# Two transformer blocks with mixed attention, convolutions and feed-forward layers

A Trainium2 kernel in Tile, and a series of changes to it. Each change is traced through the code, then its result is given.

The kernel carries 512 tokens of width 1024 through two blocks, with the residual in four `X` tiles of 128 tokens. Most operands of a projection are split into a rounded high part and a remainder, and three matmuls (high by high, and the two cross products) accumulate in one PSUM bank. Most weights pass through the tags `wst`, `whi` and `wlo` with four slots each, and phase-local tiles live in pools that are opened and closed in turn. Python generators such as `gates_left`, `fill` and `scores` are stepped by hand, so that projections, convolution taps and attention are issued interleaved. Tile derives the semaphores from the order in which the code issues reads and writes, so each read must be issued after the write that it depends on.

## The inputs

The reference program's inputs, by name, type and shape:

~~~text
x: float32 [1, 512, 1024]
norm_mix_pre: float32 [1, 1024]
norm_mix_post: float32 [1, 1024]
norm_ffn_pre: float32 [1, 1024]
norm_ffn_post: float32 [1, 1024]
w_in: float32 [1, 1024, 6440]
gla_w_alpha2: float32 [1, 16, 512]
gla_b_alpha: float32 [1, 512]
gla_norm_g: float32 [1, 256]
nsa_cmp_pe_k: float32 [1, 32, 64]
nsa_cmp_w1_k: float32 [1, 2048, 64]
nsa_cmp_w2_k: float32 [1, 64, 64]
nsa_cmp_pe_v: float32 [1, 32, 64]
nsa_cmp_w1_v: float32 [1, 2048, 64]
nsa_cmp_w2_v: float32 [1, 64, 64]
w_proj_gla: float32 [1, 1024, 1024]
w_proj_nsa: float32 [1, 512, 1024]
w_out: float32 [1, 1024, 1024]
w_ffn_gate: float32 [1, 1024, 2816]
w_ffn_up: float32 [1, 1024, 2816]
w_ffn_down: float32 [1, 2816, 1024]
g_attn_2: float32 [1, 1024]
w_in_2: float32 [1, 1024, 2816]
w_conv_a_2: float32 [1, 3, 256]
w_conv_b_2: float32 [1, 31, 256]
b_conv_b_2: float32 [1, 256]
ln_b_g_2: float32 [1, 256]
ln_b_b_2: float32 [1, 256]
w_out_2: float32 [1, 1024, 1024]
g_ffn_2: float32 [1, 1024]
w_ff1_2: float32 [1, 1024, 4096]
w_ff2_2: float32 [1, 4096, 1024]
g_final_2: float32 [1024]
~~~

## The kernel

This version passes the check below. Parts that the changes do not touch are left out, as marked.

~~~python
from contextlib import ExitStack
import concourse.bass as bass
import concourse.tile as tile
from concourse import mybir
from concourse._compat import with_exitstack
F32 = mybir.dt.float32
F32R = mybir.dt.float32r
BF16 = mybir.dt.bfloat16
I32 = mybir.dt.int32
AF = mybir.ActivationFunctionType
OP = mybir.AluOpType
AX = mybir.AxisListType
PSUM = bass.MemoryType.PSUM
BIG = 1.0e30
SBIG = 2.0 ** 100
@with_exitstack
def kernel_body(
    ctx: ExitStack,
    tc: tile.TileContext,
    x: bass.AP,
    norm_mix_pre: bass.AP,
    norm_mix_post: bass.AP,
# ... lines 23 to 40 left out
    g_attn_2: bass.AP,
    w_in_2: bass.AP,
    w_conv_a_2: bass.AP,
    w_conv_b_2: bass.AP,
# ... lines 45 to 49 left out
    w_ff1_2: bass.AP,
    w_ff2_2: bass.AP,
    g_final_2: bass.AP,
    out: bass.AP,
):
    nc = tc.nc
    V, A, P = nc.vector, nc.scalar, nc.gpsimd
    mm = nc.tensor.matmul
    RMS_EPS, LN_EPS = 1e-6, 1e-5
# ... lines 59 to 62 left out
    w_ffn_gate, w_ffn_up, w_ffn_down = w_ffn_gate[0], w_ffn_up[0], w_ffn_down[0]
    w_in_2, w_out_2, w_ff1_2, w_ff2_2 = w_in_2[0], w_out_2[0], w_ff1_2[0], w_ff2_2[0]
    H0, H1 = slice(0, 512), slice(512, 1024)
    HALF = (H0, H1)
    base = ctx.enter_context(tc.tile_pool(name="base", bufs=1))
    psum = ctx.enter_context(tc.tile_pool(name="psum", bufs=1, space=PSUM))
    BANKS = dict(mm=3, s=2, pt=2, o=1)
    def ps(tag="mm", name="ps"):
        return psum.tile([128, 512], F32, name=name, tag=tag, bufs=BANKS[tag])
    def load_x(t):
        xt = base.tile([128, 1024], F32, name="xt", tag=f"x{t}")
        nc.sync.dma_start(xt, x[t * 128:(t + 1) * 128, :])
        return xt
    def gain(src):
        g = base.tile([128, 1024], F32, name="gain", tag="gain", bufs=2)
        nc.sync.dma_start(g, src.to_broadcast([128, 1024]))
        return g
    X = [load_x(0)]
    g_pre = gain(norm_mix_pre)
    X.append(load_x(1))
    ident = base.tile([128, 128], F32, name="ident")
    P.memset(ident, 0.0)
    P.affine_select(out=ident, in_=ident, compare_op=OP.not_equal, fill=1.0, base=0,
                    pattern=[[-1, 128]], channel_multiplier=1)
    zero = base.tile([128, 512], BF16, name="zero", tag="wst", bufs=4)
    V.memset(zero, 0.0)
    warm = ps("s", "warm")
    for _ in range(16):
        mm(warm, zero[:, 0:128], zero, start=True, stop=True)
    nhalf = base.tile([128, 4], F32, name="nhalf")
    P.memset(nhalf, -0.5)
    def split_w(st, shape, pair=None):
        hi, lo = pair or (base.tile(shape, F32R, name="whi", tag="whi", bufs=4),
                          base.tile(shape, F32R, name="wlo", tag="wlo", bufs=4))
        A.copy(hi, st)
        lo_eng[0].tensor_tensor(out=lo, in0=st, in1=hi.bitcast(F32), op=OP.subtract)
        return hi, lo
    lo_eng = [V]
    def stage(shape):
        return base.tile(shape, F32, name="wst", tag="wst", bufs=4)
    def load(w, k0, kt, c0, n, step=1, pair=None):
        st = stage([128, kt, n])
        if step == 1:
            nc.sync.dma_start(st, w[k0 * 128:(k0 + kt) * 128, c0:c0 + n].rearrange("(k p) c -> p k c", p=128))
        else:
            for i in range(kt):
                k = k0 + i * step
                nc.sync.dma_start(st[:, i], w[k * 128:(k + 1) * 128, c0:c0 + n])
        return split_w(st, [128, kt, n], pair)
    def load_cols(w, c0, kt=8, n=128, pair=None):
        return load(w, 0, kt, c0, n, pair=pair)
    def split_psum(hi, lo, src, scale=None):
        if scale is None:
            A.copy(hi, src)
            V.tensor_tensor(lo, src, hi.bitcast(F32), OP.subtract)
        else:
            A.activation(hi, src, AF.Copy, scale=scale)
            V.scalar_tensor_tensor(lo, src, scale, hi.bitcast(F32), OP.mult, OP.subtract)
    def proj_T(acc, w, hT, cols=slice(0, 128), ts=slice(0, 512)):
        wh, wl = w
        xh, xl = hT
        nk = wh.shape[1]
        for k in range(nk):
            mm(acc[:, ts], wh[:, k, cols], xh[:, k, ts], start=k == 0, stop=False)
            mm(acc[:, ts], wh[:, k, cols], xl[:, k, ts], start=False, stop=False)
            mm(acc[:, ts], wl[:, k, cols], xh[:, k, ts], start=False, stop=k == nk - 1)
    def steps(gen, n=1):
        for _ in range(n):
            next(gen, None)
    def k_steps(acc, w, hT):
        for k in range(8):
            mm(acc, w[0][:, k], hT[0][:, k], start=k == 0, stop=False)
            mm(acc, w[0][:, k], hT[1][:, k], start=False, stop=False)
            mm(acc, w[1][:, k], hT[0][:, k], start=False, stop=k == 7)
            yield
    def first_tiles(tiles, ahead=()):
        accs, ws = [], list(ahead)
        for i, (w, c0, tag) in enumerate(tiles):
            accs.append(ps(tag))
            if i >= len(ahead):
                ws.append(load_cols(w, c0))
            proj_T(accs[i], ws[i], hT, ts=slice(0, 256))
            if i in (0, 2):
                flush()
        for acc, w in zip(accs, ws):
            proj_T(acc, w, hT, ts=slice(256, 512))
        return accs
    def nat_mm(aT, acc, t, chunks, mid=lambda: None, cols=slice(None)):
        s = slice(t * 128, (t + 1) * 128)
        seq = [(k, j, w) for ks, w in chunks for j, k in enumerate(ks)]
        for i, (k, j, (wh, wl)) in enumerate(seq):
            ah, al = aT(k)
            mm(acc, ah[:, s], wh[:, j, cols], start=i == 0, stop=False)
            mm(acc, ah[:, s], wl[:, j, cols], start=False, stop=False)
            mm(acc, al[:, s], wh[:, j, cols], start=False, stop=i == len(seq) - 1)
            if i == 1:
                mid()
    def nat_steps(aT, acc, t, chunks):
        s = slice(t * 128, (t + 1) * 128)
        seq = [(k, j, w) for ks, w in chunks for j, k in enumerate(ks)]
        for i, (k, j, (wh, wl)) in enumerate(seq):
            ah, al = aT(k)
            mm(acc, ah[:, s], wh[:, j, :], start=i == 0, stop=False)
            mm(acc, ah[:, s], wl[:, j, :], start=False, stop=False)
            mm(acc, al[:, s], wh[:, j, :], start=False, stop=i == len(seq) - 1)
            yield
    def half_steps(aT, w, ks, fin, half):
        chunks = [(ks[i:i + 2], load(w, ks[i], 2, half * 512, 512, step=ks[i + 1] - ks[i]))
                  for i in range(0, len(ks), 2)]
        for t in range(4):
            acc = ps("mm", "nat")
            yield from nat_steps(aT, acc, t, chunks)
            fin(t, half, acc)
    def natural(aT, w, ks, fin, c0=0, parts=None):
        for half in range(2):
            nat_half(aT, w, ks, fin, half, c0, parts)
    def nat_half(aT, w, ks, fin, half, c0=0, parts=None):
        chunks = []
        for i in range(0, len(ks), 2):
            kk = ks[i:i + 2]
            chunks.append((kk, load(w, kk[0], len(kk), c0 + half * 512, 512, step=max(kk[-1] - kk[0], 1))))
        for t in range(4):
            if t == 3 and half and parts:
                for q in (slice(0, 256), slice(256, 512)):
                    acc = ps("mm", "nat")
                    nat_mm(aT, acc[:, q], t, chunks, cols=q)
                    parts(t, q, acc[:, q])
                return
            acc = ps("mm", "nat")
            nat_mm(aT, acc, t, chunks, lambda: flush(2))
            fin(t, half, acc)
    def small(name, n=1, bufs=12):
        return base.tile([128, n], F32, name=name, tag=f"small{n}", bufs=bufs)
    def half_sq(src, half, st):
        sq = small("sq")
        A.activation(ps("o", "junk"), src, AF.Square, scale=1.0 / 32, accum_out=sq)
        if half == 0:
            P.tensor_scalar(sq, sq, RMS_EPS, None, op0=OP.add)
        st[half] = sq
    def rstd2(st):
        r = small("rstd")
        P.tensor_tensor(out=r, in0=st[0], in1=st[1], op=OP.add)
        P.tensor_tensor(out=r, in0=r, in1=nhalf[:, :1], op=OP.pow)
        return r
    def rstd_of(ss, n, eps):
        r = small("rs", n)
        P.tensor_scalar(r, ss, eps, None, op0=OP.add)
        P.tensor_tensor(out=r, in0=r, in1=nhalf[:, :n], op=OP.pow)
        return r
    def new_hT():
        return (base.tile([128, 8, 512], F32R, name="hTh", tag="hTh"),
                base.tile([128, 8, 512], F32R, name="hTl", tag="hTl"))
    def norm_T(t, g, hT):
        xn = base.tile([128, 1024], F32, name="xn", tag="xn", bufs=2)
        st = {}
        for h in range(2):
            half_sq(X[t][:, HALF[h]], h, st)
        r = rstd2(st)
        for h in range(2):
            V.scalar_tensor_tensor(xn[:, HALF[h]], X[t][:, HALF[h]], r, g[:, HALF[h]], OP.mult, OP.mult)
        def to_hT():
            for h in range(2):
                tp = ps("pt", "tp").rearrange("p (k t) -> p k t", k=4)
                for k in range(4):
                    nc.tensor.transpose(tp[:, k, :], xn[:, (h * 4 + k) * 128:(h * 4 + k + 1) * 128], ident)
                s = (slice(None), slice(h * 4, h * 4 + 4), slice(t * 128, (t + 1) * 128))
                split_psum(hT[0][s], hT[1][s], tp)
        pending.append(to_hT)
    pending = []
    def flush(least=1):
        if len(pending) >= least:
            pending.pop(0)()
    def table(name):
        tc.keep_in_program_order(A.preload_act_table_set(name))
    OFF = dict(gq=0, gk=512, gv=1024, gr=2048, ga=3072, nq=3088, kc=3600, vc=3728, ks=3856,
               vs=3984, kw=4112, vw=4240, gate=4368, mg=4392, mn=5416)
    hT = new_hT()
    def hT_k(k):
        return hT[0][:, k], hT[1][:, k]
    def pool(name):
        p = tc.tile_pool(name=name, bufs=1)
        b = p.__enter__()
        def mk(name, dt=F32, shape=(128, 512), tag=None, bufs=1):
            return b.tile(list(shape), dt, name=name, tag=tag or name, bufs=bufs)
        return p, mk
    def close(p):
        p.__exit__(None, None, None)
    p1, to = pool("p1")
    VS = to("VS", F32R, (128, 4, 2, 2, 2, 64))
    VF = to("VF", shape=(128, 4, 64))
# ... lines 253 to 256 left out
    KC = to("KC", F32R, (128, 2, 2, 32))
    VCB = [to(f"vcb{g}", F32R, (128, 4, 2, 64)) for g in range(2)]
# ... lines 259 to 261 left out
    NM = 296
# ... lines 263 to 271 left out
    def products(t):
        acc = ps("mm" if t < 3 else "s")
        nat_mm(hT_k, acc[:, 0:NM], t, wm)
        src = acc[:, 0:256].rearrange("p (b g d) -> p b g d", b=2, g=2)
        V.tensor_copy(misc[:, t, :], acc[:, 256:NM])
        split_psum(VS[:, t, :, :, 0, :], VS[:, t, :, :, 1, :], src)
        if t == 3:
            A.copy(VF.rearrange("p a d -> p (a d)"), acc[:, 0:256])
# ... lines 280 to 305 left out
    vG = [base.tile([128, 1024], F32, name="vG", tag="gain" if t < 2 else "xn", bufs=2) for t in range(4)]
    def fin_v(t, half, acc):
        A.copy(vG[t][:, HALF[half]], acc)
# ... lines 309 to 342 left out
    def v4(z):
        return z.rearrange("p (c u t) -> p c u t", u=2, t=64)
    def gla_head(hd):
# ... lines 346 to 379 left out
        AT = ATt[hd % 2]
# ... lines 381 to 383 left out
        S = None
# ... lines 385 to 387 left out
        for p in range(4):
# ... lines 389 to 395 left out
            if p < 3:
                U = ps("o", "U")
# ... lines 398 to 403 left out
                S = Sn
# ... lines 405 to 427 left out
    def compress_in(nm):
# ... lines 429 to 445 left out
        A.activation(th, hp[0:64, 0:64], AF.Tanh, scale=0.5)
        V.scalar_tensor_tensor(th, th, 1.0, hp[0:64, 0:64], OP.add, OP.mult)
        V.tensor_scalar(th, th, 0.5, None, op0=OP.mult)
        compressed[nm] = th
    compressed = {}
    def compress_k():
        yield from compress_in("k")
        hid_k = compressed["k"]
        pk = ps("s", "pk")
        mm(pk[:, 0:64], w2k.rearrange("e a d -> e (a d)"), hid_k, start=True, stop=True)
        split_psum(KC[:, :, 0, :], KC[:, :, 1, :], pk[:, 0:64].rearrange("p (g n) -> p g n", g=2))
    def compress_v():
        yield from compress_in("v")
        hid_v = compressed["v"]
        for g in range(2):
            hr = tg("hr", shape=(64, 4, 32), bufs=2)
            V.tensor_copy(hr, hid_v[:, None, g * 32:(g + 1) * 32].to_broadcast([64, 4, 32]))
            pv = ps("s", "pv")
            mm(pv[:, 0:64], hr.rearrange("p a n -> p (a n)"), w2v, start=True, stop=True)
            for a in range(4):
                split_psum(VCB[g][:, a, 0, :], VCB[g][:, a, 1, :], pv[:, 0:64], scale=blk[:, a:a + 1])
    rGs = {}
    comp = iter(())
    for hd in range(4):
        rGs[hd] = r_proj(hd)
        for _ in comp:
            pass
        gla_head(hd)
        comp = compress_k() if hd == 1 else compress_v() if hd == 2 else iter(())
        next(comp, None)
    close(pg)
    pn, tn = pool("p1n")
    negd = tn("negd")
    P.iota(negd, pattern=[[1, 512]], base=-384, channel_multiplier=-1, allow_small_or_imprecise_dtypes=True)
    P.affine_select(out=negd, in_=negd, compare_op=OP.is_ge, fill=-BIG, base=384,
                    pattern=[[-1, 512]], channel_multiplier=1)
    PCT = [(tn(f"PCh{g}", F32R), tn(f"PCl{g}", F32R)) for g in range(2)]
    KH = {(br, g): tn(f"KH{br}{g}", F32R) for br in "sw" for g in range(2)}
    KL = {(br, g): tn(f"KL{br}{g}", F32R) for br in "sw" for g in range(2)}
    QSp = [base.tile([128, 2, 512], F32R, name="QSp", tag=f"x{i}") for i in range(4)]
    QS = [QSp[h // 2][:, h % 2] for h in range(8)]
    for i in range(4):
        acc = ps()
        proj_T(acc, load_cols(w_in, OFF["nq"] + i * 128), hT)
        for u in range(2):
            s, o = slice(u * 64, u * 64 + 64), slice(64 - u * 64, 128 - u * 64)
            q = QS[2 * i + u]
            A.activation(q[s], acc[s], AF.Copy, scale=0.125)
            V.scalar_tensor_tensor(q[o], acc[s], 0.125, q[s].bitcast(F32), OP.mult, OP.subtract)
    def nsa_keys(br, nm):
        acc = ps()
        w = load_cols(w_in, OFF[nm])
        for k in range(8):
            for i, (a, b) in enumerate(((0, 0), (0, 1), (1, 0))):
                mm(acc, w[a][:, k], hT[b][:, k], start=k + i == 0, stop=k == 7 and i == 2)
                yield
        for g in range(2):
            s = slice(g * 64, g * 64 + 64)
            kh, kl = KH[br, g], KL[br, g]
            for u in range(2):
# ... lines 506 to 552 left out
    def pv_evac(o, dst, tmp):
        A.copy(tmp, o[64:128])
        V.tensor_tensor(dst, o[0:64], tmp, OP.add)
# ... lines 556 to 582 left out
    def nsa_values(h, bi):
        g = h // 4
        tt = weights.pop((h, bi))
        parts = []
        def products():
            b, rhs = parts.pop(0)
            if b == 3:
                if bi == 0:
                    o[0] = ps("o", "o")
                    lhs = VCB[g][:, h % 4].rearrange("p a d -> p (a d)")
                    mm(o[0], lhs, PCT[g][0], start=True, stop=False)
                    mm(o[0], lhs, PCT[g][1], start=False, stop=False)
                mm(o[0][0:64, b * 128:512], VF[:, 2 * bi + g, :], rhs[0], start=False, stop=False)
                return
            lhs = VS[:, b, bi, g].rearrange("p a d -> p (a d)")
            for i in range(2):
                mm(o[0][:, b * 128:512], lhs, rhs[i][:, 0:512 - 128 * b], start=False,
                   stop=bi == 1 and b == 0 and i == 1)
        for b in (3, 2, 1, 0):
            n = 512 - 128 * b
            pt = ps("pt", "pt")
            for j in range(b, 4):
                nc.tensor.transpose(pt[:, (j - b) * 128:(j - b + 1) * 128],
                                    tt[j][:, b * 128:(b + 1) * 128], ident)
            if b < 3:
                ph = tS("PTh", F32R, bufs=2)
                pl = tS("PTl", F32R, bufs=2)
                split_psum(ph[:, 0:n], pl[:, 0:n], pt[:, 0:n])
                parts.append((b, (ph, pl)))
            else:
                pf = tS("PTf", shape=(128, 128), bufs=2)
                A.copy(pf, pt[:, 0:n])
                parts.append((b, (pf,)))
            yield
            if b < 3:
                products()
            yield
        products()
        if bi:
            i, u = h // 2, h % 2
            pv_evac(o[0], oN[u * 64:u * 64 + 64, i], tS("pvt", shape=(64, 512)))
        yield
    bias, o, weights = [None], [None], {}
    def merge_gates():
        for nm in MERGE.split():
            m = len(SG) if nm == "mg" else len(SN)
            if nm == "mg":
                dst = SGp[m // 2][:, m % 2]
            else:
                if m % 2 == 0:
                    SNp.append(base.tile([128, 2, 512], F32, name="SNp", tag=f"x{m // 2}"))
                dst = SNp[-1][:, m % 2]
            (SG if nm == "mg" else SN).append(dst)
            acc = ps()
            w = load_cols(w_in, OFF[nm] + m * 128)
            yield from k_steps(acc, w, hT)
            A.activation(dst, acc, AF.Tanh, scale=0.5)
    SG, SN, SNp = [], [], []
    MERGE = "mg mg mg mn mn mg mg mn mn mg mg mn mn mg mn mn"
    gates_left = merge_gates()
    units = [(h, bi) for h in range(8) for bi in range(2)]
    steps(nsa_scores(0, 0), 5)
    for i, u in enumerate(units):
        scores = nsa_scores(*units[i + 1]) if i < 15 else iter(())
        values = nsa_values(*u)
        for j in range(4):
            steps(values)
            steps(scores)
            steps(gates_left)
            if not (j==0 and i>=6):
                steps(gates_left)
            steps(values)
        steps(values)
        steps(scores)
    steps(gates_left, 999)
    close(pS)
    close(pn)
    p4, t4 = pool("p1m")
    ON = (t4("ONh", F32R, (128, 4, 512)), t4("ONl", F32R, (128, 4, 512)))
    for i in range(4):
        A.copy(ON[0][:, i], oN[:, i])
        V.tensor_tensor(ON[1][:, i], oN[:, i], ON[0][:, i].bitcast(F32), OP.subtract)
    OG = new_hT()
    for c in range(4):
        w = load_cols(w_proj_nsa, c * 256, kt=4, n=256)
        for u in range(2):
            m = 2 * c + u
            acc = ps()
            proj_T(acc, w, ON, cols=slice(u * 128, (u + 1) * 128))
            V.scalar_tensor_tensor(SN[m], SN[m], 1.0, acc, OP.add, OP.mult)
            tp = ps("pt", "tp")
            for p in range(4):
                nc.tensor.transpose(tp[:, p * 128:(p + 1) * 128], vG[p][:, m * 128:(m + 1) * 128], ident)
            split_psum(OG[0][:, m], OG[1][:, m], tp, scale=gng[:, u:u + 1])
    MXh, MXl = [], []
    for m in range(8):
        acc = ps()
        proj_T(acc, load_cols(w_proj_gla, m * 128), OG)
        V.scalar_tensor_tensor(SG[m], SG[m], 1.0, acc, OP.add, OP.mult)
        V.scalar_tensor_tensor(SG[m], SG[m], 0.5, SN[m], OP.mult, OP.add)
        mh, ml = t4(f"MXh{m}", F32R), t4(f"MXl{m}", F32R)
        A.activation(mh, SG[m], AF.Copy, scale=0.5)
        V.scalar_tensor_tensor(ml, SG[m], 0.5, mh.bitcast(F32), OP.mult, OP.subtract)
        MXh.append(mh)
        MXl.append(ml)
    def post_norm_T(t, half, src, f, g, g_next, hT, st, eng):
        half_sq(src, half, st)
        eng.tensor_tensor(out=f[half], in0=src, in1=g[:, HALF[half]], op=OP.mult)
        if half:
            r = rstd2(st)
            for h in range(2):
                V.scalar_tensor_tensor(X[t][:, HALF[h]], f[h], r, X[t][:, HALF[h]], OP.mult, OP.add)
            norm_T(t, g_next, hT)
    g_post = gain(norm_mix_post)
    FX = [to("FX", shape=(128, 2, 512), tag=f"SGp{t}") for t in range(4)]
    X = [load_x(t) for t in range(4)]
    hT = new_hT()
    g_ffn1 = gain(norm_ffn_pre)
    stat = [{} for _ in range(4)]
    def fin_mix(t, half, acc):
        post_norm_T(t, half, acc, [FX[t][:, 0], FX[t][:, 1]], g_post, g_ffn1, hT, stat[t], V)
    natural(lambda k: (MXh[k], MXl[k]), w_out, list(range(8)), fin_mix)
    close(p4)
    close(p1)
    pc, tc3 = pool("pc")
    pf, tf = pool("pf")
    early = [tf(f"early{i}", F32R, (128, 8, 128)) for i in range(4)]
    p2, t2 = pool("p2")
    identb = tc3("identb", BF16, (128, 128))
    V.tensor_copy(identb, ident)
    smask = tc3("smask", BF16, (128, 128))
    P.memset(smask, 0.0)
    P.affine_select(out=smask, in_=smask, compare_op=OP.is_gt, fill=-SBIG, base=0,
                    pattern=[[-1, 128]], channel_multiplier=1)
    cwa = tc3("cwa", shape=(128, 2, 3))
    cwb = tc3("cwb", shape=(128, 2, 31))
    def conv_weights():
        for src, dst, k in ((w_conv_a_2, cwa, 3), (w_conv_b_2, cwb, 31)):
            cn = t2("cn", shape=(k, 256))
            nc.sync.dma_start(cn, src[0])
            for a in range(2):
                pt = ps("pt", "cwt")
                nc.tensor.transpose(pt[:, 0:k], cn[:, a * 128:(a + 1) * 128], ident[0:k, 0:k])
                A.copy(dst[:, a, :], pt[:, 0:k])
    cvec = tc3("cvec", shape=(128, 3, 2))
    for i, src in enumerate((b_conv_b_2, ln_b_g_2, ln_b_b_2)):
        nc.sync.dma_start(cvec[:, i], src.rearrange("o (a p) -> p (o a)", p=128))
    FA = [t2(f"FA{t}", shape=(128, 1024)) for t in range(4)]
    g_post = gain(norm_ffn_post)
    g_next = None
    stat = [{} for _ in range(4)]
    groups = [list(range(0, 6)), list(range(6, 14)), list(range(14, 22))]
    for gi, js in enumerate(groups):
        act = {}
        if gi == 0:
            acc = first_tiles([(w, j * 128, "s" if j else "mm") for j in range(2) for w in (w_ffn_gate, w_ffn_up)])
        for j in js:
            if gi == 0 and j < 2:
                ag, au = acc[2 * j], acc[2 * j + 1]
            else:
                ag, au = ps(), ps()
                proj_T(ag, load_cols(w_ffn_gate, j * 128), hT)
                proj_T(au, load_cols(w_ffn_up, j * 128), hT)
            if j == 8:
                conv_weights()
            sg = t2("sg", bufs=3)
            A.activation(sg, ag, AF.Silu)
            V.tensor_tensor(sg, sg, au, OP.mult)
            ah, al = t2("ah", F32R, bufs=10), t2("al", F32R, bufs=10)
            A.copy(ah, sg)
            V.tensor_tensor(al, sg, ah.bitcast(F32), OP.subtract)
            act[j] = (ah, al)
        last = gi == len(groups) - 1
        if last:
            hT = new_hT()
            g_next = gain(g_attn_2)
            ahead = [load_cols(w_in_2, c0, pair=early[i:i + 2]) for i, c0 in ((0, 1280), (2, 1792))]
        def fin_ffn(t, half, acc, gi=gi, last=last):
            f = FA[t][:, HALF[half]]
            if gi == 0:
                A.copy(f, acc)
            else:
                V.tensor_tensor(f, f, acc, OP.add)
            if last:
                post_norm_T(t, half, f, [FA[t][:, H0], FA[t][:, H1]], g_post, g_next, hT, stat[t],
                            V if half else P)
        natural(lambda k, act=act: act[k], w_ffn_down, js, fin_ffn)
    close(p2)
    p3, t3 = pool("p3")
    Y4 = [tf(f"Y{i}", F32R, (128, 2, 512), tag=f"early{i}") for i in range(4)]
    YH = [Y4[k // 2][:, k % 2] if k < 4 else t3(f"YH{k}", F32R) for k in range(8)]
    YL = [Y4[2 + k // 2][:, k % 2] if k < 4 else t3(f"YL{k}", F32R) for k in range(8)]
    QF, KF = {}, {}
    VB = [base.tile([128, 8, 2, 64], F32R, name="VB", tag="gain" if t < 2 else "xn", bufs=2) for t in range(4)]
    VB3 = t3("VB3", shape=(128, 8, 64))
    def tile_steps(accs, c0):
        accs.append(ps())
        yield from k_steps(accs[-1], load_cols(w_in_2, c0), hT)
    def pair_qk(i, accs):
        QF[i], KF[i] = t3("QF", bufs=2), t3("KF", bufs=2)
        A.activation(QF[i], accs[0], AF.Copy, scale=0.125)
        A.copy(KF[i], accs[1])
    def pair_steps(i):
        accs = []
        yield from tile_steps(accs, 1280 + i * 128)
        QF[i] = t3("QF", bufs=2)
        A.activation(QF[i], accs[0], AF.Copy, scale=0.125)
        yield from tile_steps(accs, 1792 + i * 128)
        KF[i] = t3("KF", bufs=2)
        A.copy(KF[i], accs[1])
    def v_steps():
        chunks = [([k, k + 1], load(w_in_2, k, 2, 2304, 512)) for k in range(0, 8, 2)]
        for t in range(4):
            acc = ps()
            yield from nat_steps(hT_k, acc, t, chunks)
            src = acc.rearrange("p (h d) -> p h d", h=8)
            split_psum(VB[t][:, :, 0, :], VB[t][:, :, 1, :], src)
            if t == 3:
                A.copy(VB3, src)
    def sb_scores(h):
        i, u = h // 2, h % 2
        r = slice(u * 64, u * 64 + 64)
        sticks[h] = []
        for j in range(4):
            n = 128 * (j + 1)
            z = ps("s", "z")
            mm(z[:, 0:n], QF[i][r, j * 128:(j + 1) * 128], KF[i][r, 0:n], start=True, stop=False)
            mm(z[:, n - 128:n], identb, smask, start=False, stop=True)
            e = t3("sbe", bufs=3)
            L = t3("sbL", bufs=2)
            p = t3(f"sbP{j}", shape=(128, n), bufs=2)
            A.activation(e[:, 0:n], z[:, 0:n], AF.Abs)
            A.activation(e[:, 0:n], e[:, 0:n], AF.Exp, scale=-1.0)
            A.activation(e[:, 0:n], e[:, 0:n], AF.Ln, bias=1.0)
            V.scalar_tensor_tensor(L[:, 0:n], z[:, 0:n], 0.0, e[:, 0:n], OP.min, OP.subtract)
            V.tensor_tensor_scan(e[:, 0:n - 1][:, ::-1], z[:, 1:n][:, ::-1], L[:, 0:n - 1][:, ::-1], SBIG,
                                 OP.add, OP.subtract)
            P.memset(p[:, n - 1:n], 0.0)
            A.activation(p[:, 0:n - 1], e[:, 0:n - 1], AF.Exp, scale=-1.0)
            sticks[h].append(p)
            yield
# ... lines 824 to 829 left out
        def products(b, ph, pl):
            if b == 3:
                mm(o[0:64, 384:512], VB3[:, h, :], ph, start=False, stop=False)
                return
            lhs = VB[b][:, h].rearrange("p a d -> p (a d)")
            mm(o[:, b * 128:512], lhs, ph[:, 0:512 - 128 * b], start=b == 0, stop=False)
            if b:
                mm(o[:, b * 128:512], lhs, pl[:, 0:512 - 128 * b], start=False, stop=False)
# ... lines 838 to 866 left out
    def split_y(k, src):
        A.copy(YH[k], src)
        V.tensor_tensor(YL[k], src, YH[k].bitcast(F32), OP.subtract)
    cb = [t3(f"cb{a}") for a in range(2)]
    G = [t3(f"G{a}", shape=(128, 544)) for a in range(2)]
    def log_sigmoid(dst, src, e):
        A.activation(e, src, AF.Abs)
        A.activation(e, e, AF.Exp, scale=-1.0)
        A.activation(e, e, AF.Ln, bias=1.0)
        V.scalar_tensor_tensor(dst, src, 0.0, e, OP.min, OP.subtract)
    def sigmoid(src):
        th = t3("gth")
        log_sigmoid(th, src, th)
        A.activation(th, th, AF.Exp)
        return th
    def glu_steps(a):
        accs = []
        yield from tile_steps(accs, 1024 + a * 128)
        yield from tile_steps(accs, 768 + a * 128)
        glu(a, accs)
    def glu(a, accs):
        ag, av = accs
        P.memset(G[a][:, 0:32], 0.0)
        th = sigmoid(ag)
        V.tensor_tensor(G[a][:, 32:544], th, av, OP.mult)
        ready.add(a)
    def conv_b(a, k):
        src = G[a][:, 2 + k:514 + k]
        if k == 0:
            V.tensor_scalar(cb[a], src, cwb[:, a, 0:1], cvec[:, 0, a:a + 1], op0=OP.mult, op1=OP.add)
        else:
            V.scalar_tensor_tensor(cb[a], src, cwb[:, a, k:k + 1], cb[a], OP.mult, OP.add)
    def ln_steps():
        ln = []
        for t in range(4):
            pt = ps("pt", "lt")
            for a in range(2):
                nc.tensor.transpose(pt[:, a * 128:(a + 1) * 128], cb[a][:, t * 128:(t + 1) * 128], ident)
            st = t3("lst", bufs=2, shape=(128, 6))
            mv = t3("lmv", bufs=2, shape=(128, 2))
            V.bn_stats(out=st, in_=pt[:, 0:256])
            V.bn_aggr(out=mv, in_=st)
            rs = rstd_of(mv[:, 1:2], 1, LN_EPS)
            ln.append(G[t // 2][:, t % 2 * 256:t % 2 * 256 + 256])
            V.tensor_scalar(ln[t], pt[:, 0:256], mv[:, 0:1], rs, op0=OP.subtract, op1=OP.mult)
            yield
        for a in range(2):
            yn = ps("s", "yn")
            for t in range(4):
                nc.tensor.transpose(yn[:, t * 128:(t + 1) * 128], ln[t][:, a * 128:(a + 1) * 128], ident)
            y = t3("lny", tag="gac")
            A.activation(y, yn, AF.Identity, scale=cvec[:, 1, a:a + 1], bias=cvec[:, 2, a:a + 1])
            th = sigmoid(y)
            V.tensor_tensor(th, th, y, OP.mult)
            split_y(2 + a, th)
            yield
    def gate_steps(a):
        accs = []
        for c0 in (256, 512, 0):
            yield from tile_steps(accs, c0 + a * 128)
        pc, ph, pb = accs
        c = t3("gac")
        m = t3("gam", shape=(128, 544))
        P.memset(m[:, 0:32], 0.0)
        A.copy(c, pc)
        V.tensor_tensor(m[:, 32:544], c, ph, OP.mult)
        V.tensor_scalar(c, m[:, 30:542], cwa[:, a, 0:1], None, op0=OP.mult)
        V.scalar_tensor_tensor(c, m[:, 31:543], cwa[:, a, 1:2], c, OP.mult, OP.add)
        V.scalar_tensor_tensor(c, m[:, 32:544], cwa[:, a, 2:3], c, OP.mult, OP.add)
        V.tensor_tensor(c, c, pb, OP.mult)
        split_y(a, c)
    def fin_add(t, half, acc):
        V.tensor_tensor(X[t][:, HALF[half]], X[t][:, HALF[half]], acc, OP.add)
    ready = set()
    taps = [(a, k) for a in range(2) for k in range(31)]
    def conv_taps(n):
        for _ in range(n):
            if taps and taps[0][0] in ready:
                conv_b(*taps.pop(0))
    def yT(k):
        return YH[k], YL[k]
    accs = first_tiles([(w_in_2, 1280, "mm"), (w_in_2, 1792, "mm"), (w_in_2, 1024, "mm"), (w_in_2, 768, "s")], ahead)
    pair_qk(0, accs[:2])
    table("natural_log_exp_and_others")
    glu(0, accs[2:])
    def sequence(*gens):
        for g in gens:
            yield from g
    fill = sequence(v_steps(), pair_steps(1), glu_steps(1), pair_steps(2), pair_steps(3), gate_steps(0),
                    gate_steps(1), half_steps(yT, w_out_2, [4, 5, 0, 1], fin_add, 0))
    scores = sb_scores(0)
    for j in range(4):
        steps(scores)
        steps(fill, 8)
        conv_taps(3)
    norm_b = ln_steps()
    for h in range(8):
        scores = sb_scores(h + 1) if h < 7 else iter(())
        values = sb_values(h)
        for j in range(4):
            steps(values)
            steps(fill, 2)
            conv_taps(1)
            if h == 5:
                if j == 0:
                    conv_taps(62)
                steps(norm_b, 2)
            steps(scores)
            steps(values)
            steps(fill, 2)
            conv_taps(1)
        steps(values)
    steps(fill, 999)
    nat_half(yT, w_out_2, [2, 3, 6, 7], fin_add, 0)
    hT = new_hT()
    g_next = gain(g_ffn_2)
    def fin_out2(t, half, acc):
        fin_add(t, half, acc)
        if half:
            norm_T(t, g_next, hT)
    nat_half(yT, w_out_2, list(range(8)), fin_out2, 1)
    close(p3)
    close(pf)
    close(pc)
    p4, t4 = pool("p4")
    g_fin = gain(g_final_2.rearrange("(o n) -> o n", o=1))
    stat = [{} for _ in range(4)]
    xg = {}
    for gi in range(4):
        act = {}
        js = list(range(gi * 8, gi * 8 + 8))
        if gi == 0:
            first = first_tiles([(w_ff1_2, j * 128, "mm" if j < 3 else "s") for j in range(4)])
        for j in js:
            if j < 4:
                acc = first[j]
            else:
                acc = ps()
                proj_T(acc, load_cols(w_ff1_2, j * 128), hT)
            rl = t4("rl", bufs=3)
            A.activation(rl, acc, AF.Relu)
            V.scalar_tensor_tensor(rl, acc, 0.0, rl, OP.max, OP.mult)
            ah, al = t4("ah", F32R, bufs=10), t4("al", F32R, bufs=10)
            A.copy(ah, rl)
            V.tensor_tensor(al, rl, ah.bitcast(F32), OP.subtract)
            act[j] = (ah, al)
        def fin_ff2(t, half, acc, gi=gi):
            fin_add(t, half, acc)
            if gi < 3:
                return
            xh = X[t][:, HALF[half]]
            half_sq(xh, half, stat[t])
            if half == 0:
                xg[t] = t4("xg", bufs=4)
                V.tensor_tensor(xg[t], xh, g_fin[:, H0], OP.mult)
            else:
                final(t, rstd2(stat[t]))
        def fin_last(t, q, acc):
            s = slice(512 + q.start, 512 + q.stop)
            V.tensor_tensor(X[t][:, s], X[t][:, s], acc, OP.add)
            sq = small("sq")
            A.activation(ps("o", "junk")[:, 0:256], X[t][:, s], AF.Square, scale=1.0 / 32, accum_out=sq)
            if q.start == 0:
                P.tensor_tensor(out=stat[t][0], in0=stat[t][0], in1=sq, op=OP.add)
            else:
                stat[t][1] = sq
                final(t, rstd2(stat[t]))
        def final(t, r):
            y = t4("yo", shape=(128, 1024), bufs=2)
            V.scalar_tensor_tensor(y[:, H1], X[t][:, H1], r, g_fin[:, H1], OP.mult, OP.mult)
            A.activation(y[:, H0], xg[t], AF.Copy, scale=r)
            for h in range(2):
                nc.sync.dma_start(out[t * 128:(t + 1) * 128, HALF[h]], y[:, HALF[h]])
        natural(lambda k, act=act: act[k], w_ff2_2, js, fin_ff2, parts=fin_last if gi == 3 else None)
    close(p4)
_INS = ['x', 'norm_mix_pre', 'norm_mix_post', 'norm_ffn_pre', 'norm_ffn_post', 'w_in', 'gla_w_alpha2',
        'gla_b_alpha', 'gla_norm_g', 'nsa_cmp_pe_k', 'nsa_cmp_w1_k', 'nsa_cmp_w2_k', 'nsa_cmp_pe_v',
        'nsa_cmp_w1_v', 'nsa_cmp_w2_v', 'w_proj_gla', 'w_proj_nsa', 'w_out', 'w_ffn_gate', 'w_ffn_up',
        'w_ffn_down', 'g_attn_2', 'w_in_2', 'w_conv_a_2', 'w_conv_b_2', 'b_conv_b_2', 'ln_b_g_2', 'ln_b_b_2',
        'w_out_2', 'g_ffn_2', 'w_ff1_2', 'w_ff2_2', 'g_final_2']
_OUTS = [((1, 512, 1024), 'float32')]
def kernel(**inputs):
    import numpy as _np
    import concourse.bacc as _bacc
    import concourse.tile as _tile
    from concourse import mybir as _mybir
    from concourse.bass_utils import run_bass_kernel_spmd as _run
    nc = _bacc.Bacc("TRN2", target_bir_lowering=False, num_devices=1)
    arrays, args = {}, []
    for name in _INS:
        a = _np.ascontiguousarray(inputs[name])
        arrays[f"in_{name}_dram"] = a
        args.append(nc.dram_tensor(f"in_{name}_dram", a.shape, _mybir.dt.from_np(a.dtype), kind="ExternalInput").ap())
    for i, (shape, dtype) in enumerate(_OUTS):
        dt = _mybir.dt.from_np(_np.dtype(dtype))
        args.append(nc.dram_tensor(f"out_{i}_dram", shape, dt, kind="ExternalOutput").ap())
    with _tile.TileContext(nc) as tc:
        kernel_body(tc, *args)
    r = _run(nc, [arrays], core_ids=[0])
    got = tuple(r.results[0][f"out_{i}_dram"] for i in range(len(_OUTS)))
    return got[0]
~~~

## The check

Each version is built for the chip and then run in the instruction-level simulator with its race detector on. The run must end, and the outputs must be finite and agree with the reference within bounds. A version can fail by a data race (a PSUM bank conflict among them), a semaphore race, a deadlock, NaN or inf, wrong values, a read of memory that it has not written, or a refusal by the build. The simulator fills memory that was never written with NaN and refuses most reads of bytes that still belong to an earlier tile. Tile gives a tile its slot at its first write; tiles of one tag take their slots in the order in which the code first writes them, while other ready work may be reordered; a deadlock over slots is found when the kernel is built.

## Change 1, to the kernel above

~~~diff
--- before.py
+++ after.py
@@ -147,14 +147,14 @@
         for acc, w in zip(accs, ws):
             proj_T(acc, w, hT, ts=slice(256, 512))
         return accs
-    def nat_mm(aT, acc, t, chunks, mid=lambda: None, cols=slice(None)):
+    def nat_mm(aT, acc, t, chunks, mid=lambda: None):
         s = slice(t * 128, (t + 1) * 128)
         seq = [(k, j, w) for ks, w in chunks for j, k in enumerate(ks)]
         for i, (k, j, (wh, wl)) in enumerate(seq):
             ah, al = aT(k)
-            mm(acc, ah[:, s], wh[:, j, cols], start=i == 0, stop=False)
-            mm(acc, ah[:, s], wl[:, j, cols], start=False, stop=False)
-            mm(acc, al[:, s], wh[:, j, cols], start=False, stop=i == len(seq) - 1)
+            mm(acc, ah[:, s], wh[:, j, :], start=i == 0, stop=False)
+            mm(acc, ah[:, s], wl[:, j, :], start=False, stop=False)
+            mm(acc, al[:, s], wh[:, j, :], start=False, stop=i == len(seq) - 1)
             if i == 1:
                 mid()
     def nat_steps(aT, acc, t, chunks):
@@ -173,21 +173,15 @@
             acc = ps("mm", "nat")
             yield from nat_steps(aT, acc, t, chunks)
             fin(t, half, acc)
-    def natural(aT, w, ks, fin, c0=0, parts=None):
+    def natural(aT, w, ks, fin, c0=0):
         for half in range(2):
-            nat_half(aT, w, ks, fin, half, c0, parts)
-    def nat_half(aT, w, ks, fin, half, c0=0, parts=None):
+            nat_half(aT, w, ks, fin, half, c0)
+    def nat_half(aT, w, ks, fin, half, c0=0):
         chunks = []
         for i in range(0, len(ks), 2):
             kk = ks[i:i + 2]
             chunks.append((kk, load(w, kk[0], len(kk), c0 + half * 512, 512, step=max(kk[-1] - kk[0], 1))))
         for t in range(4):
-            if t == 3 and half and parts:
-                for q in (slice(0, 256), slice(256, 512)):
-                    acc = ps("mm", "nat")
-                    nat_mm(aT, acc[:, q], t, chunks, cols=q)
-                    parts(t, q, acc[:, q])
-                return
             acc = ps("mm", "nat")
             nat_mm(aT, acc, t, chunks, lambda: flush(2))
             fin(t, half, acc)
@@ -647,10 +641,10 @@
         values = nsa_values(*u)
         for j in range(4):
             steps(values)
+            steps(gates_left)
+            if j or i < 6:
+                steps(gates_left)
             steps(scores)
-            steps(gates_left)
-            if not (j==0 and i>=6):
-                steps(gates_left)
             steps(values)
         steps(values)
         steps(scores)
@@ -1020,24 +1014,13 @@
                 xg[t] = t4("xg", bufs=4)
                 V.tensor_tensor(xg[t], xh, g_fin[:, H0], OP.mult)
             else:
-                final(t, rstd2(stat[t]))
-        def fin_last(t, q, acc):
-            s = slice(512 + q.start, 512 + q.stop)
-            V.tensor_tensor(X[t][:, s], X[t][:, s], acc, OP.add)
-            sq = small("sq")
-            A.activation(ps("o", "junk")[:, 0:256], X[t][:, s], AF.Square, scale=1.0 / 32, accum_out=sq)
-            if q.start == 0:
-                P.tensor_tensor(out=stat[t][0], in0=stat[t][0], in1=sq, op=OP.add)
-            else:
-                stat[t][1] = sq
-                final(t, rstd2(stat[t]))
-        def final(t, r):
-            y = t4("yo", shape=(128, 1024), bufs=2)
-            V.scalar_tensor_tensor(y[:, H1], X[t][:, H1], r, g_fin[:, H1], OP.mult, OP.mult)
-            A.activation(y[:, H0], xg[t], AF.Copy, scale=r)
-            for h in range(2):
-                nc.sync.dma_start(out[t * 128:(t + 1) * 128, HALF[h]], y[:, HALF[h]])
-        natural(lambda k, act=act: act[k], w_ff2_2, js, fin_ff2, parts=fin_last if gi == 3 else None)
+                r = rstd2(stat[t])
+                y = t4("yo", shape=(128, 1024), bufs=2)
+                V.scalar_tensor_tensor(y[:, H1], xh, r, g_fin[:, H1], OP.mult, OP.mult)
+                A.activation(y[:, H0], xg[t], AF.Copy, scale=r)
+                for h in range(2):
+                    nc.sync.dma_start(out[t * 128:(t + 1) * 128, HALF[h]], y[:, HALF[h]])
+        natural(lambda k, act=act: act[k], w_ff2_2, js, fin_ff2)
     close(p4)
 _INS = ['x', 'norm_mix_pre', 'norm_mix_post', 'norm_ffn_pre', 'norm_ffn_post', 'w_in', 'gla_w_alpha2',
         'gla_b_alpha', 'gla_norm_g', 'nsa_cmp_pe_k', 'nsa_cmp_w1_k', 'nsa_cmp_w2_k', 'nsa_cmp_pe_v',
~~~

The last output tile's split into two column parts (`parts`, `cols`, `fin_last`) is removed, `final` is folded into `fin_ff2`, and `gates_left` is stepped ahead of `scores` in the attention loop. Two things are to be checked: whether each `SNp` tile is first written only after the last `nsa_scores` read of the `QSp` tile sharing its tag, and whether `stat[3]` holds both half sums when `rstd2` reads it.

`QS[h]` lies in `QSp[h // 2]`, so tag `x{n}` serves heads 2n and 2n+1, which are units 4n to 4n+3. Trip i steps `nsa_scores(*units[i + 1])`, and the next trip rebinds `scores`, so the last read of each `QSp[n]` is issued in trip 2, 6, 10 or 14. Counting from 1, the activation for tile q of `MERGE` runs on step 8q+1 of `gates_left`. The `mn` pairs begin at tiles 4, 8, 12 and 15, so the first writes are steps 33, 65, 97 and 121. Trips 0 to 5 give eight steps and later trips seven, which places these in trips 4, 8 and 12 and in `steps(gates_left, 999)`. The order inside one trip therefore decides nothing for these tags.

With `gi` equal to 3, `natural` finishes half 0 for all four `t` before half 1. `half_sq` sets `st[0]`, later `st[1]`, and then `rstd2(stat[t])` runs, also for `t` 3. These make 8 `sq` and 4 `rstd` tiles, 12 against `bufs=12`, so none of them needs another's slot, and `stat[3][0]` keeps its own until `rstd2` has read it.

Verdict: it passes the check.

Result: the version passed the check.

## Change 2, on top of change 1

~~~diff
--- before.py
+++ after.py
@@ -13,6 +13,7 @@
 PSUM = bass.MemoryType.PSUM
 BIG = 1.0e30
 SBIG = 2.0 ** 100
+DBG = {}
 @with_exitstack
 def kernel_body(
     ctx: ExitStack,
@@ -66,6 +67,9 @@
     HALF = (H0, H1)
     base = ctx.enter_context(tc.tile_pool(name="base", bufs=1))
     psum = ctx.enter_context(tc.tile_pool(name="psum", bufs=1, space=PSUM))
+    def tap(name, ap):
+        if name in DBG:
+            nc.sync.dma_start(DBG[name], ap)
     BANKS = dict(mm=3, s=2, pt=2, o=1)
     def ps(tag="mm", name="ps"):
         return psum.tile([128, 512], F32, name=name, tag=tag, bufs=BANKS[tag])
@@ -135,12 +139,11 @@
             mm(acc, w[0][:, k], hT[1][:, k], start=False, stop=False)
             mm(acc, w[1][:, k], hT[0][:, k], start=False, stop=k == 7)
             yield
-    def first_tiles(tiles, ahead=()):
-        accs, ws = [], list(ahead)
+    def first_tiles(tiles):
+        accs, ws = [], []
         for i, (w, c0, tag) in enumerate(tiles):
             accs.append(ps(tag))
-            if i >= len(ahead):
-                ws.append(load_cols(w, c0))
+            ws.append(load_cols(w, c0))
             proj_T(accs[i], ws[i], hT, ts=slice(0, 256))
             if i in (0, 2):
                 flush()
@@ -467,6 +470,7 @@
         gla_head(hd)
         comp = compress_k() if hd == 1 else compress_v() if hd == 2 else iter(())
         next(comp, None)
+    tap("oG", vG[1])
     close(pg)
     pn, tn = pool("p1n")
     negd = tn("negd")
@@ -648,6 +652,7 @@
             steps(values)
         steps(values)
         steps(scores)
+    tap("oN", oN[:, 1])
     steps(gates_left, 999)
     close(pS)
     close(pn)
@@ -698,9 +703,9 @@
     natural(lambda k: (MXh[k], MXl[k]), w_out, list(range(8)), fin_mix)
     close(p4)
     close(p1)
+    for t in range(4):
+        tap(f"x1_{t}", X[t])
     pc, tc3 = pool("pc")
-    pf, tf = pool("pf")
-    early = [tf(f"early{i}", F32R, (128, 8, 128)) for i in range(4)]
     p2, t2 = pool("p2")
     identb = tc3("identb", BF16, (128, 128))
     V.tensor_copy(identb, ident)
@@ -750,7 +755,6 @@
         if last:
             hT = new_hT()
             g_next = gain(g_attn_2)
-            ahead = [load_cols(w_in_2, c0, pair=early[i:i + 2]) for i, c0 in ((0, 1280), (2, 1792))]
         def fin_ffn(t, half, acc, gi=gi, last=last):
             f = FA[t][:, HALF[half]]
             if gi == 0:
@@ -762,10 +766,11 @@
                             V if half else P)
         natural(lambda k, act=act: act[k], w_ffn_down, js, fin_ffn)
     close(p2)
+    for t in range(4):
+        tap(f"x2_{t}", X[t])
     p3, t3 = pool("p3")
-    Y4 = [tf(f"Y{i}", F32R, (128, 2, 512), tag=f"early{i}") for i in range(4)]
-    YH = [Y4[k // 2][:, k % 2] if k < 4 else t3(f"YH{k}", F32R) for k in range(8)]
-    YL = [Y4[2 + k // 2][:, k % 2] if k < 4 else t3(f"YL{k}", F32R) for k in range(8)]
+    YH = [t3(f"YH{k}", F32R) for k in range(8)]
+    YL = [t3(f"YL{k}", F32R) for k in range(8)]
     QF, KF = {}, {}
     VB = [base.tile([128, 8, 2, 64], F32R, name="VB", tag="gain" if t < 2 else "xn", bufs=2) for t in range(4)]
     VB3 = t3("VB3", shape=(128, 8, 64))
@@ -883,7 +888,6 @@
         P.memset(G[a][:, 0:32], 0.0)
         th = sigmoid(ag)
         V.tensor_tensor(G[a][:, 32:544], th, av, OP.mult)
-        ready.add(a)
     def conv_b(a, k):
         src = G[a][:, 2 + k:514 + k]
         if k == 0:
@@ -931,15 +935,13 @@
         split_y(a, c)
     def fin_add(t, half, acc):
         V.tensor_tensor(X[t][:, HALF[half]], X[t][:, HALF[half]], acc, OP.add)
-    ready = set()
     taps = [(a, k) for a in range(2) for k in range(31)]
     def conv_taps(n):
-        for _ in range(n):
-            if taps and taps[0][0] in ready:
-                conv_b(*taps.pop(0))
+        for _ in range(min(n, len(taps))):
+            conv_b(*taps.pop(0))
     def yT(k):
         return YH[k], YL[k]
-    accs = first_tiles([(w_in_2, 1280, "mm"), (w_in_2, 1792, "mm"), (w_in_2, 1024, "mm"), (w_in_2, 768, "s")], ahead)
+    accs = first_tiles([(w_in_2, 1280, "mm"), (w_in_2, 1792, "mm"), (w_in_2, 1024, "mm"), (w_in_2, 768, "s")])
     pair_qk(0, accs[:2])
     table("natural_log_exp_and_others")
     glu(0, accs[2:])
@@ -952,7 +954,7 @@
     for j in range(4):
         steps(scores)
         steps(fill, 8)
-        conv_taps(3)
+        conv_taps(2)
     norm_b = ln_steps()
     for h in range(8):
         scores = sb_scores(h + 1) if h < 7 else iter(())
@@ -960,10 +962,8 @@
         for j in range(4):
             steps(values)
             steps(fill, 2)
-            conv_taps(1)
+            conv_taps(2)
             if h == 5:
-                if j == 0:
-                    conv_taps(62)
                 steps(norm_b, 2)
             steps(scores)
             steps(values)
@@ -972,6 +972,8 @@
         steps(values)
     steps(fill, 999)
     nat_half(yT, w_out_2, [2, 3, 6, 7], fin_add, 0)
+    for k in (0, 2, 4, 7):
+        tap(f"YH{k}", YH[k].bitcast(F32))
     hT = new_hT()
     g_next = gain(g_ffn_2)
     def fin_out2(t, half, acc):
@@ -980,8 +982,9 @@
             norm_T(t, g_next, hT)
     nat_half(yT, w_out_2, list(range(8)), fin_out2, 1)
     close(p3)
-    close(pf)
     close(pc)
+    for t in range(4):
+        tap(f"x3_{t}", X[t])
     p4, t4 = pool("p4")
     g_fin = gain(g_final_2.rearrange("(o n) -> o n", o=1))
     stat = [{} for _ in range(4)]
~~~

Debug taps are added, the `early` preload and the `ready` guard are removed, all `YH`/`YL` tiles move into `p3`, and the convolution taps are re-paced. Two things are to be checked: whether `first_tiles` can hold four `whi`/`wlo` pairs until its second `proj_T` pass, and whether `glu(1)` has written `G[1]` before the first `conv_b(1, k)` is issued.

`first_tiles` calls `load_cols` four times, and each call first writes one `whi` and one `wlo`. Both tags have `bufs=4`. `flush()` between them only transposes and fills `hT`, so no fifth pair is wanted before the second `proj_T` pass. The accumulators take three `mm` banks and one `s` bank, of three and two. This place holds.

`v_steps` yields 32 times, `pair_steps(1)` 16 and `glu_steps(1)` 16, so `glu(1)` runs inside step 65 of `fill`. The opening loop takes 32 steps and each head 16, which makes exactly 64 at the end of `h` 1. The taps advance by 8 in the opening loop and by 2 plus 1 in each `j`: 29 are gone before `j` 3 of `h` 1. `conv_taps(2)` issues taps 30 and 31, and the closing `conv_taps(1)` issues tap 32, which is `conv_b(1, 0)`.

No test holds it back. It reads `G[1][:, 2:514]` while neither the memset nor the product of `glu(1)` has been issued, so the bytes still belong to earlier contents and the read is refused. On a chip `cb[1]` would take in stale data.

Verdict: it reads memory that it has not written, or goes out of bounds.

Result: the version read memory that it had not written, or went out of bounds.

~~~text
RuntimeError: Attempt to read data for sbuf tensor G1_7388 (id: 994) accessed memory that's potentially conflicting with
  - al_6892 (line 243, id: 905)
  - ah_6960 (line 243, id: 913)
~~~

## Change 3, on top of change 1

~~~diff
--- before.py
+++ after.py
@@ -883,7 +883,6 @@
         P.memset(G[a][:, 0:32], 0.0)
         th = sigmoid(ag)
         V.tensor_tensor(G[a][:, 32:544], th, av, OP.mult)
-        ready.add(a)
     def conv_b(a, k):
         src = G[a][:, 2 + k:514 + k]
         if k == 0:
@@ -931,15 +930,13 @@
         split_y(a, c)
     def fin_add(t, half, acc):
         V.tensor_tensor(X[t][:, HALF[half]], X[t][:, HALF[half]], acc, OP.add)
-    ready = set()
     taps = [(a, k) for a in range(2) for k in range(31)]
     def conv_taps(n):
-        for _ in range(n):
-            if taps and taps[0][0] in ready:
-                conv_b(*taps.pop(0))
+        for _ in range(min(n, len(taps))):
+            conv_b(*taps.pop(0))
     def yT(k):
         return YH[k], YL[k]
-    accs = first_tiles([(w_in_2, 1280, "mm"), (w_in_2, 1792, "mm"), (w_in_2, 1024, "mm"), (w_in_2, 768, "s")], ahead)
+    accs = first_tiles([(w_in_2, 1280, "mm"), (w_in_2, 1792, "mm"), (w_in_2, 1024, "mm"), (w_in_2, 768, "s")])
     pair_qk(0, accs[:2])
     table("natural_log_exp_and_others")
     glu(0, accs[2:])
@@ -952,7 +949,7 @@
     for j in range(4):
         steps(scores)
         steps(fill, 8)
-        conv_taps(3)
+        conv_taps(2)
     norm_b = ln_steps()
     for h in range(8):
         scores = sb_scores(h + 1) if h < 7 else iter(())
~~~

The `ready` guard on `conv_taps` is dropped, the opening loop issues two taps per step rather than three, and `first_tiles` no longer receives `ahead`, though `early` is still loaded. Two things are to be checked: whether `glu(1)` writes `G[1]` before `conv_taps` reaches `conv_b(1, 0)`, and whether the unread `early` tiles give up their slots to the `Y4` tiles of the same tags.

`glu(1)` runs on step 65 of `fill`, after 32 yields of `v_steps`, 16 of `pair_steps(1)` and 16 of `glu_steps(1)`. The opening loop takes 32 steps and heads 0 and 1 take 16 each, so step 65 falls in the first `steps(fill, 2)` of `h` 2. The taps number 8 after the opening loop and grow by 8 per head, so 24 are gone by then. Tap 32, `conv_b(1, 0)`, is the last one of `h` 2, well behind the write of `G[1]`. By `h` 5 there are 48; `conv_taps(1)` and `conv_taps(62)` take the other 14 before `norm_b` is stepped.

The `early` tiles are touched only in `split_w`: `A.copy(hi, st)` and the subtraction that reads `hi` and writes `lo`. A tile is released once its accessors are done, so nothing keeps these slots. `Y4` has the same 1024 words per partition and is first written by `split_y`, far later. `first_tiles` now loads four `whi`/`wlo` pairs of its own, against four slots each, and needs no fifth before its second pass.

Verdict: it passes the check.

Result: the version passed the check.

## Change 4, on top of change 1

~~~diff
--- before.py
+++ after.py
@@ -952,7 +952,7 @@
     for j in range(4):
         steps(scores)
         steps(fill, 8)
-        conv_taps(3)
+        conv_taps(2)
     norm_b = ln_steps()
     for h in range(8):
         scores = sb_scores(h + 1) if h < 7 else iter(())
@@ -960,10 +960,8 @@
         for j in range(4):
             steps(values)
             steps(fill, 2)
-            conv_taps(1)
+            conv_taps(2)
             if h == 5:
-                if j == 0:
-                    conv_taps(62)
                 steps(norm_b, 2)
             steps(scores)
             steps(values)
~~~

The convolution taps are re-paced to two per opening step and two plus one per later step, and the `conv_taps(62)` call at `h == 5` is removed. Two things are to be checked: whether all 62 `conv_b` calls are issued before `ln_steps` first reads `cb`, and whether the `ready` test keeps every `conv_b(1, k)` behind the write of `G[1]` in `glu(1)`.

There are 62 taps, 31 for each `a`. `glu(0, accs[2:])` has added 0 to `ready` before the opening loop, which issues 8 taps. Each head then offers 12, so the `conv_taps(2)` of `j` 3 in `h` 1 issues tap 31. The following `conv_taps(1)` meets `(1, 0)` with 1 not in `ready` and pops nothing. Heads 2 and 3 bring the count to 43 and 55, and the last seven go out in `h` 4 by `j` 2. `norm_b` is first stepped in `h` 5, so both `cb` tiles are complete when they are transposed, and `ln` overwrites `G` only after every tap has been issued.

`ready.add(a)` is the last line of `glu`, after the memset of `G[a][:, 0:32]` and the product into `G[a][:, 32:544]`. `glu(1)` runs on step 65 of `fill`; 32 opening steps and 16 per head put that in the first `steps(fill, 2)` of `h` 2, ahead of `conv_taps(2)`. Every `conv_b(1, k)` is thus issued after the writes, and Tile orders them by that dependency.

Verdict: it passes the check.

Result: the version passed the check.

## Change 5, on top of change 3

~~~diff
--- before.py
+++ after.py
@@ -13,6 +13,7 @@
 PSUM = bass.MemoryType.PSUM
 BIG = 1.0e30
 SBIG = 2.0 ** 100
+DBG = {}
 @with_exitstack
 def kernel_body(
     ctx: ExitStack,
@@ -66,6 +67,9 @@
     HALF = (H0, H1)
     base = ctx.enter_context(tc.tile_pool(name="base", bufs=1))
     psum = ctx.enter_context(tc.tile_pool(name="psum", bufs=1, space=PSUM))
+    def tap(name, ap):
+        if name in DBG:
+            nc.sync.dma_start(DBG[name], ap)
     BANKS = dict(mm=3, s=2, pt=2, o=1)
     def ps(tag="mm", name="ps"):
         return psum.tile([128, 512], F32, name=name, tag=tag, bufs=BANKS[tag])
@@ -91,16 +95,16 @@
         mm(warm, zero[:, 0:128], zero, start=True, stop=True)
     nhalf = base.tile([128, 4], F32, name="nhalf")
     P.memset(nhalf, -0.5)
-    def split_w(st, shape, pair=None):
-        hi, lo = pair or (base.tile(shape, F32R, name="whi", tag="whi", bufs=4),
-                          base.tile(shape, F32R, name="wlo", tag="wlo", bufs=4))
+    def split_w(st, shape):
+        hi = base.tile(shape, F32R, name="whi", tag="whi", bufs=4)
+        lo = base.tile(shape, F32R, name="wlo", tag="wlo", bufs=4)
         A.copy(hi, st)
         lo_eng[0].tensor_tensor(out=lo, in0=st, in1=hi.bitcast(F32), op=OP.subtract)
         return hi, lo
     lo_eng = [V]
     def stage(shape):
         return base.tile(shape, F32, name="wst", tag="wst", bufs=4)
-    def load(w, k0, kt, c0, n, step=1, pair=None):
+    def load(w, k0, kt, c0, n, step=1):
         st = stage([128, kt, n])
         if step == 1:
             nc.sync.dma_start(st, w[k0 * 128:(k0 + kt) * 128, c0:c0 + n].rearrange("(k p) c -> p k c", p=128))
@@ -108,9 +112,9 @@
             for i in range(kt):
                 k = k0 + i * step
                 nc.sync.dma_start(st[:, i], w[k * 128:(k + 1) * 128, c0:c0 + n])
-        return split_w(st, [128, kt, n], pair)
-    def load_cols(w, c0, kt=8, n=128, pair=None):
-        return load(w, 0, kt, c0, n, pair=pair)
+        return split_w(st, [128, kt, n])
+    def load_cols(w, c0, kt=8, n=128):
+        return load(w, 0, kt, c0, n)
     def split_psum(hi, lo, src, scale=None):
         if scale is None:
             A.copy(hi, src)
@@ -698,9 +702,9 @@
     natural(lambda k: (MXh[k], MXl[k]), w_out, list(range(8)), fin_mix)
     close(p4)
     close(p1)
+    for t in range(4):
+        tap(f"x1_{t}", X[t])
     pc, tc3 = pool("pc")
-    pf, tf = pool("pf")
-    early = [tf(f"early{i}", F32R, (128, 8, 128)) for i in range(4)]
     p2, t2 = pool("p2")
     identb = tc3("identb", BF16, (128, 128))
     V.tensor_copy(identb, ident)
@@ -750,7 +754,6 @@
         if last:
             hT = new_hT()
             g_next = gain(g_attn_2)
-            ahead = [load_cols(w_in_2, c0, pair=early[i:i + 2]) for i, c0 in ((0, 1280), (2, 1792))]
         def fin_ffn(t, half, acc, gi=gi, last=last):
             f = FA[t][:, HALF[half]]
             if gi == 0:
@@ -762,10 +765,11 @@
                             V if half else P)
         natural(lambda k, act=act: act[k], w_ffn_down, js, fin_ffn)
     close(p2)
+    for t in range(4):
+        tap(f"x2_{t}", X[t])
     p3, t3 = pool("p3")
-    Y4 = [tf(f"Y{i}", F32R, (128, 2, 512), tag=f"early{i}") for i in range(4)]
-    YH = [Y4[k // 2][:, k % 2] if k < 4 else t3(f"YH{k}", F32R) for k in range(8)]
-    YL = [Y4[2 + k // 2][:, k % 2] if k < 4 else t3(f"YL{k}", F32R) for k in range(8)]
+    YH = [t3(f"YH{k}", F32R) for k in range(8)]
+    YL = [t3(f"YL{k}", F32R) for k in range(8)]
     QF, KF = {}, {}
     VB = [base.tile([128, 8, 2, 64], F32R, name="VB", tag="gain" if t < 2 else "xn", bufs=2) for t in range(4)]
     VB3 = t3("VB3", shape=(128, 8, 64))
@@ -957,10 +961,8 @@
         for j in range(4):
             steps(values)
             steps(fill, 2)
-            conv_taps(1)
+            conv_taps(2)
             if h == 5:
-                if j == 0:
-                    conv_taps(62)
                 steps(norm_b, 2)
             steps(scores)
             steps(values)
@@ -969,6 +971,8 @@
         steps(values)
     steps(fill, 999)
     nat_half(yT, w_out_2, [2, 3, 6, 7], fin_add, 0)
+    for k in (0, 2, 4, 7):
+        tap(f"YH{k}", YH[k].bitcast(F32))
     hT = new_hT()
     g_next = gain(g_ffn_2)
     def fin_out2(t, half, acc):
@@ -977,8 +981,9 @@
             norm_T(t, g_next, hT)
     nat_half(yT, w_out_2, list(range(8)), fin_out2, 1)
     close(p3)
-    close(pf)
     close(pc)
+    for t in range(4):
+        tap(f"x3_{t}", X[t])
     p4, t4 = pool("p4")
     g_fin = gain(g_final_2.rearrange("(o n) -> o n", o=1))
     stat = [{} for _ in range(4)]
~~~

Debug taps are added, `early` and the `pair` arguments are removed, all `YH`/`YL` tiles move into `p3`, and `conv_taps` is re-paced without its `conv_taps(62)` call. Two things are to be checked: whether `fill` has run `glu(1)`, writing `G[1]`, before `conv_b(1, 0)` is issued, and whether both `cb` tiles have received all 31 taps before `ln_steps` transposes them.

`fill` reaches `glu(1)` only when it resumes after 64 yields: 8 for each of four `t` in `v_steps`, 16 in `pair_steps(1)` and 16 in `glu_steps(1)`. The opening loop spends 32 steps, `h` 0 and `h` 1 spend 16 each, and the 65th comes in `h` 2. On the other side, `conv_taps` issues 8 taps in the opening loop and three in every `j` while taps remain. That makes 20 after `h` 0 and 32 after `h` 1.

Taps 1 to 31 belong to `a` 0, so tap 32 is `conv_b(1, 0)`, issued by the last `conv_taps(1)` of `h` 1, one step of `fill` too soon. The version it starts from has no `ready` test to stop it. `conv_b` reads `G[1][:, 2:514]`, which no instruction has yet written; the simulator refuses bytes that are still an earlier tile's.

The count for `cb` would hold: 56 taps by the end of `h` 3 and 62 in `j` 1 of `h` 4, ahead of `ln_steps` in `h` 5. The early tap remains the fault, and on a chip it would put stale values into `cb[1]`.

Verdict: it reads memory that it has not written, or goes out of bounds.

Result: the version read memory that it had not written, or went out of bounds.

~~~text
RuntimeError: Attempt to read data for sbuf tensor G1_7388 (id: 994) accessed memory that's potentially conflicting with
  - al_6892 (line 244, id: 905)
  - ah_6960 (line 244, id: 913)
~~~
